# A change to a kernel

A Trainium2 kernel in raw Bass. Each change is traced through the code before it is run; then its result is given, and at the end why.

## The inputs

From the reference program:

~~~python
D_MODEL = 1024
BATCH = 1
SEQ = 1024
DEPTH = 2
H_MLA = 8
MLA_NOPE = 64
MLA_ROPE = 32
MLA_V = 64
Q_LORA = 384
KV_LORA = 256
H_DSA = 4
DSA_DIM = 64
H_IDX = 8
D_IDX = 32
TOPK_MAX = 256
H_DIFF = 4
DIFF_QK = 32
DIFF_V = 2 * DIFF_QK
D_MIX = H_MLA * MLA_V + H_DSA * DSA_DIM + H_DIFF * DIFF_V
D_FF = 4 * D_MODEL
N_BUCKETS = 32
MAX_DISTANCE = 128
N_BIAS_HEADS = H_DSA + H_DIFF
ROPE_BASE = 10000.0
Q_BLOCK = 128
EPS = 1e-6
NEG = -1e30
IN_SPLITS = (
    Q_LORA, KV_LORA, MLA_ROPE,
    H_DSA * DSA_DIM, DSA_DIM, DSA_DIM,
    H_IDX * D_IDX, D_IDX, H_IDX,
    H_DIFF * 2 * DIFF_QK, H_DIFF * 2 * DIFF_QK, H_DIFF * DIFF_V,
)
IN_OFFSETS = tuple(int(o) for o in np.cumsum(IN_SPLITS)[:-1])
N_IN = int(sum(IN_SPLITS))
kernel_name = "hymba_mla_dsa_diff_trunk"
_drawn_inputs = setup_inputs
def setup_inputs(seed: int = 0) -> dict:
    key = jax.random.key(seed)
    ks = jax.random.split(key, 16)
    f32 = jnp.float32
    def nrm(k, shape, fan_in):
        return jax.random.normal(k, shape, f32) * (fan_in ** -0.5)
    def gain(k, shape):
        return 1.0 + 0.05 * jax.random.normal(k, shape, f32)
    return {
        "x": jax.random.normal(ks[0], (BATCH, SEQ, D_MODEL), f32),
        "positions": jnp.broadcast_to(jnp.arange(SEQ, dtype=jnp.int32), (BATCH, SEQ)),
        "rel_bias": 0.5 * jax.random.normal(ks[1], (N_BUCKETS, N_BIAS_HEADS), f32),
        "norm_attn": gain(ks[2], (DEPTH, D_MODEL)),
        "w_in": nrm(ks[3], (DEPTH, D_MODEL, N_IN), D_MODEL),
        "q_norm": gain(ks[4], (DEPTH, Q_LORA)),
        "w_uq": nrm(ks[5], (DEPTH, Q_LORA, H_MLA * (MLA_NOPE + MLA_ROPE)), Q_LORA),
        "kv_norm": gain(ks[6], (DEPTH, KV_LORA)),
        "w_ukv": nrm(ks[7], (DEPTH, KV_LORA, H_MLA * (MLA_NOPE + MLA_V)), KV_LORA),
        "diff_lambda": 0.1 * jax.random.normal(ks[8], (DEPTH, 4, DIFF_QK), f32),
        "diff_subln": gain(ks[9], (DEPTH, DIFF_V)),
        "w_out": nrm(ks[10], (DEPTH, D_MIX, D_MODEL), D_MIX),
        "norm_mlp": gain(ks[11], (DEPTH, D_MODEL)),
        "w_up": nrm(ks[12], (DEPTH, D_MODEL, D_FF), D_MODEL),
        "w_down": nrm(ks[13], (DEPTH, D_FF, D_MODEL), D_FF),
        "norm_final": gain(ks[14], (D_MODEL,)),
    }
def setup_inputs(seed=0):
    import zlib
    import numpy as np
    out = dict(_drawn_inputs(seed))
    spreads = {}
    factors = {'q_norm': 8.0, 'kv_norm': 5.039}
    for name, (base, spread) in spreads.items():
        noise = np.random.default_rng([zlib.crc32(name.encode()), seed]).standard_normal(out[name].shape)
        drawn = base * np.exp(spread * noise) if base else spread * noise
        out[name] = __import__('jax').numpy.asarray(drawn.astype(out[name].dtype))
    for name, factor in factors.items():
        out[name] = (out[name] * factor).astype(out[name].dtype)
    return out
~~~

## The kernel

This version passes the check below. Parts that the changes do not touch are left out, as marked.

~~~python
import math
from contextlib import ExitStack
import numpy as np
import concourse.bass as bass
from concourse import mybir
ALU = mybir.AluOpType
ACT = mybir.ActivationFunctionType
AX = mybir.AxisListType
F32 = mybir.dt.float32
F32R = mybir.dt.float32r
BF16 = mybir.dt.bfloat16
I32 = mybir.dt.int32
U32 = mybir.dt.uint32
P = 128
D = 1024
S = 1024
L = 2
NT = S // P
KD = D // P
HALF = 512
Q_LORA, KV_LORA = 384, 256
KQ, KKV = Q_LORA // P, KV_LORA // P
NOPE, ROPE, VD = 64, 32, 64
QKD = NOPE + ROPE
H_IDX, TOPK = 8, 256
# ... lines 26 to 28 left out
KG = GF // P
PIECES = [("up", 0), ("up", 1), ("up", 2), ("down", 0, 0), ("up", 3), ("down", 0, 1), ("down", 1, 0), ("down", 1, 1)]
NPC = len(PIECES)
# ... lines 32 to 37 stand in the diff
IDX_SCALE = (32 ** -0.5) * (H_IDX ** -0.5)
AHEAD = 1
RAW_FREE = 2
UP_AHEAD = 3
DOWN_AHEAD = 9
C_CQ, C_CKV, C_KR, C_QB, C_KB, C_VB, C_QI, C_KI, C_WI, C_QC, C_KC, C_VC = (
    0, 384, 640, 672, 928, 992, 1056, 1312, 1344, 1352, 1608, 1864)
TILES = ([[(C_QI, P)], [(C_QI + P, P)], [(C_KB, 64), (C_KR, 32), (C_KI, 32)]]
         + [[(C_CQ + P * k, P)] for k in range(3)] + [[(C_CKV + P * k, P)] for k in range(2)]
         + [[(C_QB + P * k, P)] for k in range(2)] + [[(C_QC + P * k, P)] for k in range(2)]
# ... lines 48 to 55 stand in the diff
NIX = len(SC_T) * H_IDX
CC = {}
_at = 0
for _n, _w in (("ident", 128), ("causal", 128), ("blk", 128), ("bmask", 240), ("T", 1), ("freq", 1), ("off", 1),
               ("phase", 1), ("sgn", 1), ("m32", 4), ("m64", 2), ("lam", 4)):
    CC[_n] = (_at, _at + _w)
    _at += _w
CCW = _at
# ... lines 64 to 67 left out
def constants():
# ... lines 69 to 81 left out
    put("sgn", np.where((p >= 96) & (p < 112), -1, 1)[:, None])
    put("m32", p[:, None] // 32 == np.arange(4)[None, :])
    put("m64", p[:, None] // 64 == np.arange(2)[None, :])
    li = [0.8 - 0.6 * math.exp(-0.3 * l) for l in range(L)]
# ... lines 86 to 92 stand in the diff
        self.n += 1
        self.eng.drain().then_inc(self.sem, 1)
        if l is None:
            self.eng.wait_ge(self.sem, 5 * self.n)
        else:
            self.eng.wait_ge(self.sem, l * (5 * self.PER_LAYER) + 5 * self.n)
        self.stand()
    def stand(self):
        self.eng.sem_inc(self.stood, 1)
# ... lines 102 to 106 left out
GROUPS = []
# ... lines 108 to 114 left out
def build(nc, A, out):
    ctx = ExitStack()
    with ctx:
        def sb(name, shape, dt=F32, on=ctx):
            return on.enter_context(nc.sbuf_tensor(name, shape, dt))
        def sem(name):
            return ctx.enter_context(nc.semaphore(name))
        bias_d = nc.dram_tensor("bias_scratch", [S * NB, S], F32, kind="Internal").ap()
        xs = sb("xs", [P, NT, D])
        cc = sb("cc", [P, CCW])
        ropeT = sb("ropeT", [P, S])
# ... lines 126 to 131 stand in the diff
            posf = sb("posf", [P, S], F32, early)
            thr = sb("thr", [P, S // 4], F32, early)
            tb = sb("tb", [P, 2, NB], F32, early)
# ... lines 135 to 149 stand in the diff
            h2l = sb("h2l", [P, KD, S], F32R, mlp)
            raw = sb("raw", [P, 2, S], F32, mlp)
            with ExitStack() as norm2:
                hb = sb("hb", [P, 2, S], F32, norm2)
# ... lines 154 to 160 left out
        hT = sb("hT", [P, KD, S])
        act = sb("act", [P, 18 * 1024 + 512])
        sc = sb("sc", [P, SC_W])
        selm = sb("selm", [P, SC_W], BF16)
        Pr = sb("Pr", [P, 4, S])
        PT = sb("PT", [P, 2, S])
        vp = sb("vp", [P, NT, P])
# ... lines 168 to 176 left out
        cqT, ckvT, qbT = part(KQ), part(KKV), part(2)
        kbR = part(1)
        vb = part(NT, 64)
        qiT, kiR = part(2), part(1)
        qcT, kcT = part(2), part(2)
        vc = part(NT, 256)
        krT = part(1)
        assert o <= 18 * 1024 + 512
        wtok = act[:, 0:KD * TOKW].rearrange("p (k n) -> p k n", k=KD)
# ... lines 186 to 191 left out
        g_q, g_kv = gains[:, 2 * KD:2 * KD + KQ], gains[:, 2 * KD + KQ:2 * KD + KQ + KKV]
        g_sub = gains[:, 2 * KD + KQ + KKV:]
        ss, rs = st[:, 0:8], st[:, 8:16]
        mx, nmx, rsum, rrec = st[:, 16:20], st[:, 20:24], st[:, 24:28], st[:, 28:32]
        lsum, lexp, nlam, gsub2 = st[:, 32:34], st[:, 34:36], st[:, 36:37], st[:, 37:38]
        cnt = st[:, 40:46]
# ... lines 198 to 206 stand in the diff
        def split_of(piece, up, down):
            if piece[0] == "up":
                return up[:, piece[1] % 2]
            return down[:, piece[1], 2 * piece[2]:2 * piece[2] + 2, :]
        def const(name):
            return cc[:, CC[name][0]:CC[name][1]]
        ps = ctx.enter_context(nc.psum_tensor("ps", [P, 8, HALF], F32))
        def pair(k):
            return ps[:, 2 * k:2 * k + 2, :].rearrange("p b n -> p (b n)")
# ... lines 216 to 222 stand in the diff
        gains_in = sem("gains_in")
        ss_ready, var_ready, std_ready = sem("ss_ready"), sem("var_ready"), sem("std_ready")
        hrow_ready, hturned, hcopied = sem("hrow_ready"), sem("hturned"), sem("hcopied")
        win_in = [sem("win_in0"), sem("win_in1")]
# ... lines 227 to 234 stand in the diff
        for kind in ("m", "s", "d"):
            at[kind] = {n: sem(f"{kind}_{n}") for n in ("q_ready", "v_ready", "s_ready", "max_ready", "s_free", "exp_done",
                                                        "p_ready", "turned", "pt_ready", "o_ready", "o_copied")}
        bias_in = {k: [sem(f"{k}_bias_in{j}") for j in range(4)] for k in ("s", "d")}
        dsq_ready, dsum_ready, dvar_ready, dstd_ready = (sem("dsq_ready"), sem("dsum_ready"), sem("dvar_ready"),
                                                         sem("dstd_ready"))
        wo_in, out_ready, out_added = sem("wo_in"), sem("out_ready"), sem("out_added")
        h2_scaled, h2_lead = sem("h2_scaled"), sem("h2_lead")
        raw_in = [sem("raw_in0"), sem("raw_in1")]
        lead_ready, raw_used = sem("lead_ready"), sem("raw_used")
        up_ready, up_relu, up_squared, up_lead, up_done = (sem("up_ready"), sem("up_relu"), sem("up_squared"),
                                                           sem("up_lead"), sem("up_done"))
        down_ready, down_added = sem("down_ready"), sem("down_added")
        gfin_in, y_ready, y_stored = sem("gfin_in"), sem("y_ready"), [sem("y_stored0"), sem("y_stored1")]
# ... lines 249 to 257 left out
        def layer(v, l, *rest):
            w = v[(bass.ds(l, 1), slice(None)) + rest]
            return w.rearrange("a p k n -> (a p) k n")
        def win_count(m):
# ... lines 262 to 270 stand in the diff
            meet = Meeting(sp, met, stood)
            for b in range(2):
                sp.sem_inc(bias_stored[b], AHEAD)
            sp.dma_start(cc[:], A["consts"]).then_inc(consts_in, 16)
# ... lines 275 to 282 left out
            sp.wait_ge(x_in, 16 * NT)
# ... lines 284 to 289 left out
            for b in range(2):
                sp.wait_ge(bias_stored[b], AHEAD + 16 * 32)
            meet()
            with sp.Fori(0, L) as l:
                sp.dma_start(gains[:], A["gains"][bass.ds(l, 1)].rearrange("a p k -> (a p) k")).then_inc(gains_in, 16)
# ... lines 295 to 297 left out
                def load_tile(m):
                    at_ = 0
                    for c, w in TILES[m]:
                        sp.dma_start(Pr[:, m % 2, :].rearrange("p (k n) -> p k n", k=KD)[:, :, at_:at_ + w],
                                     layer(win_v, l, slice(None), slice(c, c + w))).then_inc(win_in[m % 2], 16)
# ... lines 303 to 309 stand in the diff
                for m in range(2, NM):
# ... lines 311 to 317 stand in the diff
                    sp.dma_start(wuq[:], layer(wuq_v, l, slice(None), bass.ds(hp * (2 * QKD), 2 * QKD)))\
                      .then_inc(wq_in, 16)
                    for k in range(KKV):
                        cols = wukv_v[bass.ds(l, 1), :, k, bass.ds(hp * (2 * P), 2 * P)]
# ... lines 322 to 326 left out
                for kind, maps, first_head in (("s", 1, 0), ("d", 2, 4)):
                    sm = at[kind]
                    with sp.Fori(0, 2) as hp:
                        for u, (i, a) in enumerate(UNITS):
                            old = max(u - 3, 0) * maps
                            sp.wait_ge(sm["s_free"], AHEAD + l * (2 * NU * maps) + hp * (NU * maps) + old)
                            n = (i + 1) * P
                            src = bias_v[i * P:(i + 1) * P, bass.ds(hp * 2 + (first_head + a), 1), 0:n]
# ... lines 335 to 343 left out
                with sp.Fori(0, NG) as g:
                    for j, piece in enumerate(PIECES):
                        sp.wait_ge(raw_used, l * (NPC * NG) + g * NPC + (j + 1))
                        if piece[0] == "up":
                            to = raw[:, j % 2, :].rearrange("p (k n) -> p k n", k=KD)
                            v = layer(wup_v, l, slice(None), bass.ds(g * GF + piece[1] * P, P))
                        else:
                            _, h, r = piece
                            to = raw[:, j % 2, :].rearrange("p (k n) -> p k n", k=2)
                            v = layer(wdn_v, l, bass.ds(g * KG + 2 * r, 2), slice(HALF * h, HALF * h + HALF))
                        sp.dma_start(to, v).then_inc(raw_in[j % 2], 16)
                meet(l)
            meet.layers_done()
            sp.dma_start(vp[:].rearrange("p t n -> p (t n)"), A["norm_final"].partition_broadcast(P)).then_inc(gfin_in, 16)
            for t in range(NT):
                sp.wait_ge(y_ready, t + 1)
                sp.dma_start(out_v[:, t, :], Pr[:, t % 2, :]).then_inc(y_stored[t % 2], 16)
            for j in range(2):
                sp.wait_ge(y_stored[j], 16 * (NT // 2))
        @block.gpsimd
# ... lines 364 to 372 stand in the diff
                        pool.wait_ge(lead_ready, l * (NPC * NG) + g * NPC + (j + 1))
                        pool.tensor_tensor(split_of(piece, wul, wdl), raw_of(j), split_of(piece, wuh, wdh).bitcast(F32),
                                           ALU.subtract).then_inc(raw_used, 1)
                meet(l)
        @block.tensor
        def _(pe):
# ... lines 379 to 381 left out
            for x in (steps_used, hp_ready, *(at[k]["o_ready"] for k in "msd")):
                pe.sem_inc(x, AHEAD)
            pe.wait_ge(bias_setup, 1)
            for i in range(NT):
                n = (i + 1) * P
                halves = [(c, min(HALF, n - c)) for c in range(0, n, HALF)]
                with pe.Fori(0, 4) as v:
                    for b in range(2):
                        if i == 0:
                            pe.wait_ge(bias_copied, AHEAD + v * 2)
                        else:
                            pe.wait_ge(bias_copied, AHEAD + v * 2 + (8 * i + b - 1))
                        for s in range(4):
# ... lines 395 to 401 stand in the diff
                                       bmask16[:, bass.ds(v * -32 + (112 - 16 * b), P)],
                                       start=False, stop=True, skip_group_check=True)
                        mm.then_inc(bias_ready, 1)
            meet()
            def norm(nidx, rows):
                for t in range(NT):
                    pe.wait_ge(hrow_ready, nidx * NT + t + 1)
                    if t >= 2:
                        pe.wait_ge(hcopied, nidx * NT + t - 1)
                    for k in range(KD):
                        mm = pe.transpose(pair(t % 2)[:, P * k:P * k + P], rows[:, t % 2, P * k:P * k + P],
                                          const("ident"))
                    mm.then_inc(hturned, 1)
            def attention(kind, maps, l, hp, pairs, scores):
# ... lines 416 to 418 left out
                def turn_(u):
                    i, a = UNITS[u]
                    pe.wait_ge(sm["p_ready"], base + u + 1)
                    for g in range(LAST_GROUP[u - 1] if u else 0, LAST_GROUP[u]):
                        _, b0, nb = GROUPS[g]
# ... lines 424 to 426 left out
                        for b in range(nb):
                            mm = pe.transpose(ps[:, 4 + g % 2, P * b:P * b + P],
                                              Pr[:, slot, P * (b0 + b):P * (b0 + b) + P], const("ident"))
                        mm.then_inc(sm["turned"], 1)
                def pv(u):
# ... lines 432 to 435 left out
                    for b in range(i + 1):
                        w = vb[:, b, :] if kind == "s" else vp[:, b, 64 * a:64 * a + 64]
                        mm = pe.matmul(ps[0:64, 6 + u % 2, 0:P], w, PT[:, u % 2, P * b:P * b + P],
# ... lines 439 to 448 left out
            with pe.Fori(0, L) as l:
                norm(l * 2, PT)
                meet(l)
                def acc_tile(m, h):
# ... lines 453 to 455 left out
                    if a >= 4:
                        pe.wait_ge(proj_copied, l * NACC + a - 3)
                    w = Pr[:, m % 2, :].rearrange("p (k n) -> p k n", k=KD)
                    for k in range(KD):
                        mm = pe.matmul(ps[:, 4 + a % 4, :], w[:, k, :], hT[:, k, HALF * h:HALF * h + HALF],
                                       start=(k == 0), stop=(k == KD - 1))
                    mm.then_inc(proj_ready, 1)
                for m in range(EARLY):
# ... lines 464 to 476 stand in the diff
                    pe.wait_ge(iq_ready, l * NIX + j + 1)
                    if j >= 2:
                        pe.wait_ge(is_relu, l * NIX + j - 1)
                    for c in range(0, n, HALF):
                        w = min(HALF, n - c)
# ... lines 482 to 499 stand in the diff
                    pe.wait_ge(wq_in, l * 320 + hp * 80 + 80)
                    pe.wait_ge(sm["o_copied"], AHEAD + l * (4 * NU) + hp * NU)
# ... lines 502 to 506 left out
                    for a in range(2):
                        for h in range(2):
                            to = bank()
                            for k in range(KQ):
                                mm = pe.matmul(to[0:QKD, :], wuq[:, k, QKD * a:QKD * a + QKD],
                                               cqT[:, k, HALF * h:HALF * h + HALF], start=(k == 0), stop=(k == KQ - 1))
                            mm.then_inc(hp_ready, 1)
                            g += 1
                    for h in range(2):
                        to = bank()
                        for k in range(KKV):
                            mm = pe.matmul(to, wukv[:, 0, k, :], ckvT[:, k, HALF * h:HALF * h + HALF],
# ... lines 519 to 521 left out
                    for h in range(2):
                        to = bank()
# ... lines 524 to 531 left out
                    def scores(u, c, base):
# ... lines 533 to 536 left out
                        for c0 in range(0, n, HALF):
                            w = min(HALF, n - c0)
                            last = c0 + w == n
                            mm = pe.matmul(pair(u % 2)[:, c0:c0 + w], qkT[0:QKD, a, P * i:P * i + P],
                                           qkT[0:QKD, 2 + a, c0:c0 + w], start=True, stop=not last,
                                           skip_group_check=True)
                        mm = pe.matmul(pair(u % 2)[:, n - P:n], ident16[:], caus16, start=False, stop=True,
                                       skip_group_check=True)
                        mm.then_inc(sm["s_ready"], 1)
                    attention("m", 1, l, hp, 4, scores)
                meet(l)
                with pe.Fori(0, 2) as hp:
                    sm = at["s"]
                    def scores(u, c, base):
# ... lines 551 to 553 left out
                        if u >= 2:
                            pe.wait_ge(sm["s_free"], AHEAD + base + u - 1)
                        for c0 in range(0, n, HALF):
                            w = min(HALF, n - c0)
# ... lines 558 to 564 stand in the diff
                    attention("s", 1, l, hp, 2, scores)
                meet(l)
                with pe.Fori(0, 2) as hp:
                    sm = at["d"]
                    def scores(u, c, base):
# ... lines 570 to 575 left out
                        if u >= 1:
                            pe.wait_ge(sm["s_free"], AHEAD + base * 2 + 2 * u + c - 1)
                        for c0 in range(0, n, HALF):
                            w = min(HALF, n - c0)
                            mm = pe.matmul(pair(c)[:, c0:c0 + w], qpad[:, 2 * (u % 2) + c, :],
# ... lines 581 to 586 left out
                for t in range(2):
                    for h in range(2):
                        mm = pe.matmul(ps[:, 2 * t + h, :], const("blk"), Pr[:, t, HALF * h:HALF * h + HALF],
# ... lines 590 to 648 left out
        def _(act_):
# ... lines 650 to 706 left out
            with act_.Fori(0, L) as l:
                squares(l * 2, [PT[:, 0, :], PT[:, 1, :], Pr[:, 2, :], Pr[:, 3, :]])
                meet(l)
                def copy(to, frm, scale=1.0):
                    return act_.activation(to, frm, ACT.Copy, scale=scale)
                def copy_tile(m, h):
                    a = acc_index(m, h)
                    act_.wait_ge(proj_ready, l * NACC + a + 1)
                    b = ps[:, 4 + a % 4, :]
                    hs = slice(HALF * h, HALF * h + HALF)
                    if m < 2:
                        r = copy(qiT[:, m, hs], b)
                    elif m == 2:
                        copy(kbR[0:64, 0, hs], b[0:64, :])
                        copy(kbR[64:128, 0, hs], b[0:64, :])
# ... lines 722 to 731 stand in the diff
                        r = copy(qcT[:, m - 10, hs], b, DIFF_SCALE)
                    else:
                        r = copy(kcT[:, m - 12, hs], b)
                    r.then_inc(proj_copied, 1)
# ... lines 736 to 748 stand in the diff
                    if j >= 2:
                        act_.wait_ge(is_ready, l * NIX + j - 1)
                    act_.activation(qpad[:, j % 2, :], qiT[:, h // 4, P * i:P * i + P], ACT.Copy,
                                    scale=const("m32")[:, h % 4:h % 4 + 1]).then_inc(iq_ready, 1)
                padded(0)
                for j in range(NIX):
                    if j + 1 < NIX:
                        padded(j + 1)
                    n = (SC_T[j // H_IDX] + 1) * P
                    act_.wait_ge(is_ready, l * NIX + j + 1)
# ... lines 759 to 774 stand in the diff
                with act_.Fori(0, 4) as hp:
                    g = 0
                    for a in range(2):
                        for h in range(2):
                            act_.wait_ge(hp_ready, AHEAD + l * 32 + hp * 8 + (g + 1))
# ... lines 780 to 782 left out
                    for h in range(2):
                        act_.wait_ge(hp_ready, AHEAD + l * 32 + hp * 8 + (g + 1))
                        hs = slice(HALF * h, HALF * h + HALF)
                        copy(qkT[0:64, 2, hs], ps[0:64, 4 + g % 4, :])
                        copy(qkT[0:64, 3, hs], ps[64:128, 4 + g % 4, :]).then_inc(hp_copied, 1)
                        g += 1
                    act_.wait_ge(at["m"]["o_ready"], AHEAD + l * (4 * NU) + hp * NU)
# ... lines 790 to 866 left out
        def _(dve):
            meet = Meeting(dve, met, stood)
            for x in [at[k][n] for k in "msd" for n in ("o_copied", "s_free")]:
                dve.sem_inc(x, AHEAD)
            dve.memset(tb[:], 0.0).then_inc(table_clear, 1)
            dve.memset(ones[:], 1.0)
            dve.memset(Dst[:].bitcast(F32), 0.0)
# ... lines 874 to 882 stand in the diff
                dve.tensor_scalar(thr[rows, :], posf[rows, :].rearrange("p (g q) -> p q g", q=4)[:, q, :],
                                  cc[rows, CC["T"][0]:CC["T"][1]], None, ALU.subtract)
# ... lines 885 to 891 left out
            for k in range(2):
                for s in range(4):
                    for q in range(4):
                        rows = slice(32 * q, 32 * q + 32)
# ... lines 896 to 922 stand in the diff
                    for b in range(2):
# ... lines 924 to 933 stand in the diff
            def norm(nidx, gain, rows, dst, l_of=None):
                dve.wait_ge(ss_ready, nidx + 1)
                dve.tensor_scalar(ss, ss, 1.0 / D, EPS, ALU.mult, ALU.add).then_inc(var_ready, 1)
# ... lines 937 to 939 left out
                def empty(t):
                    dve.wait_ge(hturned, nidx * NT + t + 1)
                    to = dst[:, :, P * t:P * t + P] if dst is not None else \
                        raw[:, t % 2, :].rearrange("p (k n) -> p k n", k=KD)
                    dve.tensor_tensor(to, pair(t % 2).rearrange("p (k n) -> p k n", k=KD),
                                      gain[:, :, None].broadcast_to([P, KD, P]), ALU.mult).then_inc(hcopied, 1)
# ... lines 946 to 965 left out
            def rope(rows_of):
                x = rows_of(slice(64, 96))
                dve.stream_shuffle(qsw[96:128, :], x, [(r + 16) % 32 for r in range(32)])
                dve.drain()
                dve.tensor_tensor(qsw[64:96, :], qsw[96:128, :], ropeT[96:128, :], ALU.mult)
                dve.tensor_tensor(x, x, ropeT[64:96, :], ALU.mult)
                dve.drain()
                return dve.tensor_tensor(x, x, qsw[64:96, :], ALU.add)
            def search():
                def count(op, against):
                    for j, i in enumerate(SC_T):
                        n = (i + 1) * P
                        dve.tensor_scalar(selm[:, SC_OFF[i]:SC_OFF[i] + n], sc[:, SC_OFF[i]:SC_OFF[i] + n],
                                          against(j), None, op, ALU.add,
# ... lines 980 to 987 left out
                dve.memset(bit, 1 << 30)
                dve.memset(inc, -2147483648)
# ... lines 990 to 996 stand in the diff
                    dve.drain()
                    count(ALU.is_ge, lambda j: cand.bitcast(F32)[:, j:j + 1])
                    dve.scalar_tensor_tensor(inc, cnt, float(TOPK), bit, ALU.is_ge, ALU.mult)
                    dve.drain()
# ... lines 1001 to 1026 stand in the diff
                gbase = l * (pairs * NGR) + hp * NGR
                def slot_of(u, c):
                    return (u % 4) if maps == 1 else 2 * (u % 2) + c
                def maxima(u):
                    i, a = UNITS[u]
                    n = (i + 1) * P
                    for c in range(maps):
# ... lines 1034 to 1047 left out
                        src = pair(u % 2 if maps == 1 else c)[:, 0:n]
# ... lines 1049 to 1067 left out
                def emptied(u):
                    i, a = UNITS[u]
                    dve.wait_ge(sm["o_ready"], AHEAD + base + u + 1)
                    to = mixT[64 * a:64 * a + 64, bass.ds(hp + tile0, 1), P * i:P * i + P]
# ... lines 1072 to 1078 left out
                    if 0 <= s - 1 < NU:
                        normed(s - 1)
            with dve.Fori(0, L) as l:
# ... lines 1082 to 1087 stand in the diff
                    to = sc[:, SC_OFF[i]:SC_OFF[i] + n]
                    dve.wait_ge(is_relu, l * NIX + j + 1)
                    if h == 0:
# ... lines 1091 to 1093 left out
                    r.then_inc(is_added, 1)
                    dve.drain()
                    if h == H_IDX - 1:
                        dve.tensor_tensor(to[:, n - P:n], to[:, n - P:n], const("causal"), ALU.add)
                dve.drain()
                rope(lambda rows: krT[rows, 0, :])
                dve.drain()
# ... lines 1101 to 1124 stand in the diff
                        dve.wait_ge(hp_copied, l * 32 + hp * 8 + 2 * (a + 1))
                        meet.stand()
                        rope(lambda rows: qkT[rows, a, :]).then_inc(roped, 1)
# ... lines 1128 to 1208 left out
    A = {n: nc.dram_tensor(f"in_{n}", s, d, kind="ExternalInput").ap() for n, (s, d) in shapes.items()}
# ... lines 1210 to 1220 left out
~~~

## The check

Each version is built for the chip and then run in the instruction-level simulator with its race detector on. The run must end, and the outputs must be finite and agree with the reference within bounds. A version can fail by a data race, a semaphore race, a deadlock, NaN or inf, wrong values, a read of memory that it has not written, or a refusal by the build. The simulator fills memory that was never written with NaN and refuses most reads of bytes that still belong to an earlier tile.

## Change 1, to the kernel above

~~~diff
--- before.py
+++ after.py
@@ -32,6 +32,7 @@
 EPS = 1e-6
 NEG = -1e30
 NB = 8
+STEP_SLOTS = 4
 MLA_SCALE = QKD ** -0.5
 DSA_SCALE = 64 ** -0.5
 DIFF_SCALE = 32 ** -0.5
@@ -48,8 +49,10 @@
          + [[(C_KC + P * k, P)] for k in range(2)])
 NM = len(TILES)
 EARLY = 3
-TOKW = 64 + 8 + 256
-NACC = 2 * NM + NT
+LATENTS_DONE = EARLY + 5
+TOKV = 64 + 256
+TOKW = TOKV + 8
+NACC = 2 * NM + 1 + NT
 SC_T = list(range(2, NT))
 SC_OFF = {i: sum((j + 1) * P for j in SC_T if j < i) for i in SC_T}
 SC_W = sum((j + 1) * P for j in SC_T)
@@ -86,7 +89,7 @@
     put("lam", np.array([[li[0], 1 - li[0], li[1], 1 - li[1]]]))
     return c
 class Meeting:
-    PRE, PER_LAYER = 1, 10
+    PRE, PER_LAYER = 1, 9
     def __init__(self, eng, sem, stood):
         self.eng, self.sem, self.stood, self.n = eng, sem, stood, 0
     def __call__(self, l=None):
@@ -126,6 +129,7 @@
         ident16 = sb("ident16", [P, P], BF16)
         ones = sb("ones", [P, P])
         causal16 = sb("causal16", [P, P], BF16)
+        drop16 = sb("drop16", [P, P], BF16)
         caus16 = causal16[:]
         with ExitStack() as early:
             posi = sb("posi", [P, S], I32, early)
@@ -135,15 +139,17 @@
             dif = sb("dif", [P, NB], F32, early)
             dsp = sb("dsp", [P, 2, NB], F32R, early)
             Dst = sb("Dst", [P, 2, 4, P], F32R, early)
-            Mr = sb("Mr", [P, 2, S], F32R, early)
+            Mr = sb("Mr", [P, STEP_SLOTS, S], F32R, early)
             bout = sb("bout", [P, 2, S], F32, early)
             bmask16 = sb("bmask16", [P, 240], BF16, early)
             ang = sb("ang", [P, S], F32, early)
             turn = sb("turn", [P, S], F32, early)
+            turned_back = sb("turned_back", [P, S], F32, early)
         gains = sb("gains", [P, 2 * KD + KQ + KKV + 1])
         lamb = sb("lamb", [P, 4, 32])
         wi = sb("wi", [P, NT, H_IDX])
         st = sb("st", [P, 64])
+        crms, minus_half = sb("crms", [P, 2, NT]), sb("minus_half", [P, 2, NT])
         keys = sb("keys", [P, 6, 6], I32)
         with ExitStack() as mlp:
             h2h = sb("h2h", [P, KD, S], F32R, mlp)
@@ -198,9 +204,9 @@
         need = st[:, 46:52]
         key, cand, kmask, bit, inc, ge = (keys[:, j, :] for j in range(6))
         def sq_slot(k):
-            return Pr[:, k, :] if k < 4 else PT[:, 0, :]
+            return [Pr[:, 2, :], Pr[:, 3, :], PT[:, 0, :], PT[:, 1, :], vp[:].rearrange("p t n -> p (t n)")][k]
         def rs_slot(n):
-            return PT[:, 1, :] if n == 0 else vp[:].rearrange("p t n -> p (t n)")
+            return Pr[:, 2 + n, :]
         def raw_of(j):
             v = raw[:, j % 2, :]
             return v.rearrange("p (k n) -> p k n", k=KD if PIECES[j][0] == "up" else 2)
@@ -216,7 +222,7 @@
         met, stood = sem("met"), sem("stood")
         consts_in, pos_in, table_in, x_in = sem("consts_in"), sem("pos_in"), sem("table_in"), sem("x_in")
         table_clear = sem("table_clear")
-        bias_setup, angle_ready, rope_made = sem("bias_setup"), sem("angle_ready"), sem("rope_made")
+        bias_setup, posf_ready, angle_ready, rope_made = sem("bias_setup"), sem("posf_ready"), sem("angle_ready"), sem("rope_made")
         steps_ready, steps_used = sem("steps_ready"), sem("steps_used")
         bias_ready, bias_copied = sem("bias_ready"), sem("bias_copied")
         bias_stored = [sem("bias_stored0"), sem("bias_stored1")]
@@ -227,8 +233,8 @@
         wtok_in = sem("wtok_in")
         proj_ready, proj_copied = sem("proj_ready"), sem("proj_copied")
         iq_ready, is_ready, is_relu, is_added = sem("iq_ready"), sem("is_ready"), sem("is_relu"), sem("is_added")
-        sq_ready, sqsum_ready, cvar_ready, cstd_ready = (sem("sq_ready"), sem("sqsum_ready"), sem("cvar_ready"),
-                                                         sem("cstd_ready"))
+        sq_ready, sqsum_ready, csum_copied = sem("sq_ready"), sem("sqsum_ready"), sem("csum_copied")
+        diag_ready, rms_spread, rms_copied = sem("diag_ready"), sem("rms_spread"), sem("rms_copied")
         lam_sum, lam_exp = sem("lam_sum"), sem("lam_exp")
         wq_in, hp_ready, hp_copied, roped = sem("wq_in"), sem("hp_ready"), sem("hp_copied"), sem("roped")
         at = {}
@@ -262,9 +268,10 @@
             return (sum(len(TILES[j]) for j in range(m % 2, m + 1, 2)),
                     sum(len(TILES[j]) for j in range(m % 2, NM, 2)))
         def acc_index(m, h):
-            return 2 * m + h if m < EARLY else 2 * m + h + NT
+            return 2 * m + h if m < EARLY else 2 * m + h + 1 + NT
+        WI_INDEX = 2 * EARLY
         def tok_index(t):
-            return 2 * EARLY + t
+            return WI_INDEX + 1 + t
         block = ctx.enter_context(nc.Block())
         @block.sync
         def _(sp):
@@ -303,7 +310,7 @@
                         at_ += w
                 load_tile(0)
                 load_tile(1)
-                for c, w, to in ((C_VB, 64, 0), (C_WI, 8, 64), (C_VC, 256, 72)):
+                for c, w, to in ((C_WI, 8, TOKV), (C_VB, 64, 0), (C_VC, 256, 64)):
                     sp.dma_start(wtok[:, :, to:to + w], layer(win_v, l, slice(None), slice(c, c + w)))\
                       .then_inc(wtok_in, 16)
                 meet(l)
@@ -311,7 +318,6 @@
                     sp.wait_ge(proj_ready, l * NACC + acc_index(m - 2, 1) + 1)
                     meet.stand()
                     load_tile(m)
-                meet(l)
                 meet(l)
                 with sp.Fori(0, 4) as hp:
                     sp.wait_ge(hp_ready, AHEAD + l * 32 + hp * 8)
@@ -364,9 +370,53 @@
         def _(pool):
             meet = Meeting(pool, met, stood)
             pool.sem_inc(raw_used, RAW_FREE)
+            two_pi = 2 * math.pi
+            c1 = 6.28125
+            c2 = float(np.float32(round((two_pi - c1) * 2 ** 20) / 2 ** 20))
+            c3 = two_pi - c1 - c2
+            magic = 1.5 * 2 ** 23
+            pool.wait_ge(posf_ready, 1)
+            pool.tensor_scalar(ang[:], posf[:], const("freq"), None, ALU.mult)
+            pool.drain()
+            pool.tensor_scalar(turn[:], ang[:], 1 / two_pi, const("off"), ALU.mult, ALU.add)
+            pool.drain()
+            pool.tensor_scalar(turn[:], turn[:], magic, None, ALU.add)
+            pool.drain()
+            pool.tensor_scalar(turn[:], turn[:], -magic, None, ALU.add)
+            pool.drain()
+            for c in (c1, c2, c3):
+                pool.tensor_scalar(turned_back[:], turn[:], -c, None, ALU.mult)
+                pool.drain()
+                pool.tensor_tensor(ang[:], ang[:], turned_back[:], ALU.add)
+                pool.drain()
+            pool.tensor_scalar(turn[:], ang[:], const("phase"), 3.1415925, ALU.add, ALU.min)
+            pool.drain()
+            pool.tensor_scalar(turn[:], turn[:], -3.1415925, None, ALU.max).then_inc(angle_ready, 1)
+            pool.wait_ge(rope_made, 1)
+            pool.tensor_scalar(ropeT[:], ropeT[:], const("sgn"), None, ALU.mult)
             meet()
             with pool.Fori(0, L) as l:
-                for _ in range(Meeting.PER_LAYER - 1):
+                meet(l)
+                pool.memset(minus_half[:], -0.5)
+                pool.wait_ge(proj_copied, l * NACC + acc_index(7, 1) + 1)
+                meet.stand()
+                pool.wait_ge(csum_copied, l + 1)
+                meet.stand()
+                pool.tensor_scalar(crms[:], crms[:], EPS, None, ALU.add)
+                pool.drain()
+                pool.tensor_tensor(crms[:], crms[:], minus_half[:], ALU.pow)
+                pool.drain()
+                for n_ in range(2):
+                    r = pool.tensor_tensor(PT[:, n_, :].rearrange("p (t n) -> p t n", t=NT),
+                                           const("ident")[:, None, :].broadcast_to([P, NT, P]),
+                                           crms[:, n_, :, None].broadcast_to([P, NT, P]), ALU.mult)
+                r.then_inc(diag_ready, 1)
+                for n_, dst in enumerate((cqT, ckvT)):
+                    pool.wait_ge(rms_copied, l * 2 + n_ + 1)
+                    meet.stand()
+                    for k in range(dst.shape[1]):
+                        pool.tensor_tensor(dst[:, k, :], dst[:, k, :], rs_slot(n_), ALU.mult)
+                for _ in range(Meeting.PER_LAYER - 2):
                     meet(l)
                 with pool.Fori(0, NG) as g:
                     for j, piece in enumerate(PIECES):
@@ -395,7 +445,7 @@
                             pe.wait_ge(steps_ready, v * 8 + (32 * i + 4 * b + s + 1))
                             for h, (c, w) in enumerate(halves):
                                 for k in range(2):
-                                    mm = pe.matmul(pair(b)[:, c:c + w], Dst[:, k, s, :], Mr[:, s % 2, c:c + w],
+                                    mm = pe.matmul(pair(b)[:, c:c + w], Dst[:, k, s, :], Mr[:, s % STEP_SLOTS, c:c + w],
                                                    start=(s == 0 and k == 0), stop=False, skip_group_check=True)
                             mm.then_inc(steps_used, 1)
                         mm = pe.matmul(pair(b)[:, n - P:n], ident16[:],
@@ -464,13 +514,12 @@
                     for h in range(2):
                         acc_tile(m, h)
                 pe.wait_ge(wtok_in, l * 48 + 48)
+                pe.wait_ge(proj_copied, l * NACC + WI_INDEX - 3)
                 for t in range(NT):
-                    a = tok_index(t)
-                    pe.wait_ge(proj_copied, l * NACC + a - 3)
                     for k in range(KD):
-                        mm = pe.matmul(ps[:, 4 + a % 4, 0:TOKW], hT[:, k, P * t:P * t + P], wtok[:, k, :],
-                                       start=(k == 0), stop=(k == KD - 1))
-                    mm.then_inc(proj_ready, 1)
+                        mm = pe.matmul(ps[:, 4 + WI_INDEX % 4, H_IDX * t:H_IDX * t + H_IDX], hT[:, k, P * t:P * t + P],
+                                       wtok[:, k, TOKV:TOKW], start=(k == 0), stop=(k == KD - 1))
+                mm.then_inc(proj_ready, 1)
                 for j in range(NIX):
                     i = SC_T[j // H_IDX]
                     n = (i + 1) * P
@@ -482,18 +531,31 @@
                         mm = pe.matmul(pair(j % 2)[:, c:c + w], qpad[:, j % 2, :], kiR[:, 0, c:c + w],
                                        start=True, stop=True)
                     mm.then_inc(is_ready, 1)
+                for t in range(NT):
+                    a = tok_index(t)
+                    pe.wait_ge(proj_copied, l * NACC + a - 3)
+                    for k in range(KD):
+                        mm = pe.matmul(ps[:, 4 + a % 4, 0:TOKV], hT[:, k, P * t:P * t + P], wtok[:, k, 0:TOKV],
+                                       start=(k == 0), stop=(k == KD - 1))
+                    mm.then_inc(proj_ready, 1)
                 for m in range(EARLY, NM):
                     for h in range(2):
                         acc_tile(m, h)
-                meet(l)
-                for n_, (k0, kn) in enumerate(((0, KQ), (KQ, KKV))):
-                    pe.wait_ge(sq_ready, l * (KQ + KKV) + k0 + kn)
-                    for h in range(2):
-                        for k in range(kn):
-                            src = sq_slot(k0 + k)
-                            mm = pe.matmul(ps[:, 2 * n_ + h, :], ones[:], src[:, HALF * h:HALF * h + HALF],
-                                           start=(k == 0), stop=(k == kn - 1))
-                    mm.then_inc(sqsum_ready, 1)
+                    if m == LATENTS_DONE:
+                        pe.wait_ge(sq_ready, l * 2 * (KQ + KKV) + 2 * (KQ + KKV))
+                        for n_, (k0, kn) in enumerate(((0, KQ), (KQ, KKV))):
+                            for t in range(NT):
+                                for k in range(kn):
+                                    mm = pe.matmul(ps[:, 0, NT * n_ + t:NT * n_ + t + 1],
+                                                   sq_slot(k0 + k)[:, P * t:P * t + P], ones[:, 0:1],
+                                                   start=(k == 0), stop=(k == kn - 1))
+                        mm.then_inc(sqsum_ready, 1)
+                    if m == LATENTS_DONE + 2:
+                        pe.wait_ge(diag_ready, l + 1)
+                        for j in range(4):
+                            mm = pe.matmul(ps[:, j, :], ones[:], PT[:, j // 2, HALF * (j % 2):HALF * (j % 2) + HALF],
+                                           start=True, stop=True)
+                        mm.then_inc(rms_spread, 1)
                 meet(l)
                 with pe.Fori(0, 4) as hp:
                     sm = at["m"]
@@ -558,7 +620,7 @@
                             mm = pe.matmul(pair(u % 2)[:, c0:c0 + w], qpad[:, u % 2, :], kbR[:, 0, c0:c0 + w],
                                            start=True, stop=(i < 2), skip_group_check=True)
                             if i >= 2:
-                                mm = pe.matmul(pair(u % 2)[:, c0:c0 + w], ident16[:],
+                                mm = pe.matmul(pair(u % 2)[:, c0:c0 + w], drop16[:],
                                                selm[:, SC_OFF[i] + c0:SC_OFF[i] + c0 + w], start=False, stop=True,
                                                skip_group_check=True)
                         mm.then_inc(sm["s_ready"], 1)
@@ -722,10 +784,11 @@
                         copy(krT[64:96, 0, hs], b[64:96, :])
                         for q in range(4):
                             r = copy(kiR[32 * q:32 * q + 32, 0, hs], b[96:128, :])
-                    elif m < 6:
-                        r = copy(cqT[:, m - 3, hs], b)
                     elif m < 8:
-                        r = copy(ckvT[:, m - 6, hs], b)
+                        copy(cqT[:, m - 3, hs] if m < 6 else ckvT[:, m - 6, hs], b,
+                             g_q[:, m - 3:m - 2] if m < 6 else g_kv[:, m - 6:m - 5])
+                        act_.activation(sq_slot(m - 3)[:, hs], b, ACT.Square).then_inc(sq_ready, 1)
+                        r = act_.drain()
                     elif m < 10:
                         r = copy(qbT[:, m - 8, hs], b, DSA_SCALE)
                     elif m < 12:
@@ -736,13 +799,9 @@
                 for m in range(EARLY):
                     for h in range(2):
                         copy_tile(m, h)
-                for t in range(NT):
-                    a = tok_index(t)
-                    act_.wait_ge(proj_ready, l * NACC + a + 1)
-                    b = ps[:, 4 + a % 4, :]
-                    copy(vb[:, t, :], b[:, 0:64])
-                    copy(wi[:, t, :], b[:, 64:72], IDX_SCALE)
-                    copy(vc[:, t, :], b[:, 72:TOKW]).then_inc(proj_copied, 1)
+                act_.wait_ge(proj_ready, l * NACC + WI_INDEX + 1)
+                copy(wi[:].rearrange("p t n -> p (t n)"), ps[:, 4 + WI_INDEX % 4, 0:NT * H_IDX], IDX_SCALE)\
+                    .then_inc(proj_copied, 1)
                 act_.drain()
                 def padded(j):
                     i, h = SC_T[j // H_IDX], j % H_IDX
@@ -759,16 +818,27 @@
                     if j >= 2:
                         act_.wait_ge(is_added, l * NIX + j - 1)
                     act_.activation(PT[:, j % 2, 0:n], pair(j % 2)[:, 0:n], ACT.Relu).then_inc(is_relu, 1)
+                for t in range(NT):
+                    a = tok_index(t)
+                    act_.wait_ge(proj_ready, l * NACC + a + 1)
+                    b = ps[:, 4 + a % 4, :]
+                    copy(vb[:, t, :], b[:, 0:64])
+                    copy(vc[:, t, :], b[:, 64:TOKV]).then_inc(proj_copied, 1)
+                act_.wait_ge(is_added, l * NIX + NIX)
+                meet.stand()
                 for m in range(EARLY, NM):
                     for h in range(2):
                         copy_tile(m, h)
-                meet(l)
-                for k in range(KQ + KKV):
-                    src = cqT[:, k, :] if k < KQ else ckvT[:, k - KQ, :]
-                    act_.activation(sq_slot(k), src, ACT.Square).then_inc(sq_ready, 1)
-                for n_ in range(2):
-                    act_.wait_ge(cvar_ready, l * 2 + n_ + 1)
-                    act_.activation(rs_slot(n_), rs_slot(n_), ACT.Sqrt).then_inc(cstd_ready, 1)
+                    if m == LATENTS_DONE:
+                        act_.wait_ge(sqsum_ready, l + 1)
+                        meet.stand()
+                        for n_, width in enumerate((Q_LORA, KV_LORA)):
+                            r = copy(crms[:, n_, :], ps[:, 0, NT * n_:NT * n_ + NT], 1.0 / width)
+                        r.then_inc(csum_copied, 1)
+                    if m == LATENTS_DONE + 2:
+                        act_.wait_ge(rms_spread, l + 1)
+                        for n_ in range(2):
+                            copy(rs_slot(n_), pair(n_)).then_inc(rms_copied, 1)
                 act_.wait_ge(lam_sum, l + 1)
                 act_.activation(lexp, lsum, ACT.Exp).then_inc(lam_exp, 1)
                 meet(l)
@@ -874,9 +944,10 @@
             dve.wait_ge(consts_in, 16)
             dve.tensor_copy(ident16[:], const("ident"))
             dve.tensor_copy(caus16, const("causal"))
+            dve.tensor_scalar(drop16[:], const("ident"), NEG, None, ALU.mult)
             dve.tensor_copy(bmask16[:], const("bmask"))
             dve.wait_ge(pos_in, 16)
-            dve.tensor_copy(posf[:], posi[:])
+            dve.tensor_copy(posf[:], posi[:]).then_inc(posf_ready, 1)
             dve.drain()
             for q in range(4):
                 rows = slice(32 * q, 32 * q + 32)
@@ -896,27 +967,6 @@
                         c = (4 * s + q) * NB
                         dve.tensor_copy(Dst[rows, k, s, c:c + NB], dsp[rows, k, :].bitcast(F32))
             dve.drain().then_inc(bias_setup, 1)
-            two_pi = 2 * math.pi
-            c1 = 6.28125
-            c2 = float(np.float32(round((two_pi - c1) * 2 ** 20) / 2 ** 20))
-            c3 = two_pi - c1 - c2
-            magic = 1.5 * 2 ** 23
-            dve.tensor_scalar(ang[:], posf[:], const("freq"), None, ALU.mult)
-            dve.drain()
-            dve.tensor_scalar(turn[:], ang[:], 1 / two_pi, const("off"), ALU.mult, ALU.add)
-            dve.drain()
-            dve.tensor_scalar(turn[:], turn[:], magic, None, ALU.add)
-            dve.drain()
-            dve.tensor_scalar(turn[:], turn[:], -magic, None, ALU.add)
-            dve.drain()
-            for c in (c1, c2, c3):
-                dve.scalar_tensor_tensor(ang[:], turn[:], -c, ang[:], ALU.mult, ALU.add)
-                dve.drain()
-            dve.tensor_scalar(turn[:], ang[:], const("phase"), 3.1415925, ALU.add, ALU.min)
-            dve.drain()
-            dve.tensor_scalar(turn[:], turn[:], -3.1415925, None, ALU.max).then_inc(angle_ready, 1)
-            dve.wait_ge(rope_made, 1)
-            dve.tensor_scalar(ropeT[:], ropeT[:], const("sgn"), None, ALU.mult)
             for i in range(NT):
                 n = (i + 1) * P
                 with dve.Fori(0, 4) as v:
@@ -924,10 +974,10 @@
                         for s in range(4):
                             j = 4 * b + s
                             if i == 0:
-                                dve.wait_ge(steps_used, AHEAD + v * 8 + max(j - 1, 0))
+                                dve.wait_ge(steps_used, AHEAD + v * 8 + max(j + 1 - STEP_SLOTS, 0))
                             else:
-                                dve.wait_ge(steps_used, AHEAD + v * 8 + (32 * i + j - 1))
-                            dve.tensor_scalar(Mr[:, s % 2, 0:n], posf[:, 0:n],
+                                dve.wait_ge(steps_used, AHEAD + v * 8 + (32 * i + j + 1 - STEP_SLOTS))
+                            dve.tensor_scalar(Mr[:, s % STEP_SLOTS, 0:n], posf[:, 0:n],
                                               thr[:, bass.ds(v * 8 + (32 * i + j), 1)], None, ALU.is_le)\
                                .then_inc(steps_ready, 1)
             meet()
@@ -990,7 +1040,7 @@
                 dve.drain()
                 dve.tensor_tensor(kmask, kmask, inc, ALU.bitwise_or)
                 dve.drain()
-                with dve.Fori(0, 31):
+                def next_bit():
                     dve.tensor_tensor(cand, key, bit, ALU.bitwise_or)
                     dve.drain()
                     dve.tensor_tensor(cand, cand, kmask, ALU.bitwise_xor)
@@ -1001,26 +1051,30 @@
                     dve.tensor_tensor(key, key, inc, ALU.bitwise_or)
                     dve.tensor_scalar(bit.bitcast(U32), bit.bitcast(U32), 1, None, ALU.logical_shift_right)
                     dve.drain()
+                with dve.Fori(0, 31):
+                    next_bit()
                 dve.tensor_tensor(cand, key, kmask, ALU.bitwise_xor)
                 dve.drain()
                 t = cand.bitcast(F32)
                 count(ALU.is_gt, lambda j: t[:, j:j + 1])
                 dve.tensor_scalar(need, cnt, -1.0, float(TOPK), ALU.mult, ALU.add)
                 dve.drain()
-                for j, i in enumerate(SC_T):
-                    n = (i + 1) * P
-                    sl = slice(SC_OFF[i], SC_OFF[i] + n)
-                    eq, rank = PT[:, 0, 0:n], PT[:, 1, 0:n]
-                    dve.tensor_scalar(eq, sc[:, sl], t[:, j:j + 1], None, ALU.is_equal)
+                where = [(j, slice(SC_OFF[i], SC_OFF[i] + (i + 1) * P), (i + 1) * P) for j, i in enumerate(SC_T)]
+                ranks = [qiT[:, 0, :], qiT[:, 1, :], kiR[:, 0, :]]
+                for j, sl, n in where:
+                    dve.tensor_scalar(selm[:, sl], sc[:, sl], t[:, j:j + 1], None, ALU.is_equal)
+                dve.drain()
+                for part_ in (where[:3], where[3:]):
+                    for j, sl, n in part_:
+                        dve.tensor_tensor_scan(ranks[j % 3][:, 0:n], selm[:, sl], selm[:, sl], 0.0, ALU.add, ALU.max)
                     dve.drain()
-                    dve.tensor_tensor_scan(rank, eq, eq, 0.0, ALU.add, ALU.max)
+                    for j, sl, n in part_:
+                        dve.scalar_tensor_tensor(selm[:, sl], ranks[j % 3][:, 0:n], need[:, j:j + 1], selm[:, sl],
+                                                 ALU.is_gt, ALU.mult)
                     dve.drain()
-                    dve.scalar_tensor_tensor(eq, rank, need[:, j:j + 1], eq, ALU.is_le, ALU.mult)
-                    dve.drain()
-                    dve.scalar_tensor_tensor(eq, sc[:, sl], t[:, j:j + 1], eq, ALU.is_gt, ALU.add)
-                    dve.drain()
-                    dve.tensor_scalar(selm[:, sl], eq, -1.0, -NEG, ALU.add, ALU.mult)
-                    dve.drain()
+                for j, sl, n in where:
+                    dve.scalar_tensor_tensor(selm[:, sl], sc[:, sl], t[:, j:j + 1], selm[:, sl], ALU.is_lt, ALU.add)
+                dve.drain()
             def attention(kind, maps, l, hp, pairs, tile0):
                 sm = at[kind]
                 base = l * (pairs * NU) + hp * NU
@@ -1082,6 +1136,12 @@
                 dve.wait_ge(gains_in, l * 32 + 32)
                 norm(l * 2, g_attn, PT, hT)
                 meet(l)
+                for j in range(2):
+                    dve.tensor_tensor_reduce(lamb[:, 2 * j, :], lamb[:, 2 * j, :], lamb[:, 2 * j + 1, :], 1.0, 0.0,
+                                             ALU.mult, ALU.add, lsum[:, j:j + 1])
+                dve.tensor_copy(st[:, 52:54], cc[:, bass.ds(l * 2 + CC["lam"][0], 2)])
+                dve.drain().then_inc(lam_sum, 1)
+                dve.tensor_scalar(gsub2, g_sub, st[:, 53:54], None, ALU.mult)
                 for j in range(NIX):
                     i, h = SC_T[j // H_IDX], j % H_IDX
                     n = (i + 1) * P
@@ -1101,24 +1161,6 @@
                 search()
                 for a in range(2):
                     dve.tensor_copy(qkT[64:96, 2 + a, :], krT[64:96, 0, :])
-                meet(l)
-                for n_, (dst, gain, kn, width) in enumerate(((cqT, g_q, KQ, Q_LORA), (ckvT, g_kv, KKV, KV_LORA))):
-                    dve.wait_ge(sqsum_ready, l * 2 + n_ + 1)
-                    dve.tensor_scalar(rs_slot(n_), pair(n_), 1.0 / width, EPS, ALU.mult, ALU.add)\
-                       .then_inc(cvar_ready, 1)
-                for n_, (dst, gain, kn, width) in enumerate(((cqT, g_q, KQ, Q_LORA), (ckvT, g_kv, KKV, KV_LORA))):
-                    dve.wait_ge(cstd_ready, l * 2 + n_ + 1)
-                    dve.reciprocal(rs_slot(n_), rs_slot(n_))
-                    dve.drain()
-                    for k in range(kn):
-                        dve.scalar_tensor_tensor(dst[:, k, :], dst[:, k, :], gain[:, k:k + 1], rs_slot(n_),
-                                                 ALU.mult, ALU.mult)
-                for j in range(2):
-                    dve.tensor_tensor_reduce(lamb[:, 2 * j, :], lamb[:, 2 * j, :], lamb[:, 2 * j + 1, :], 1.0, 0.0,
-                                             ALU.mult, ALU.add, lsum[:, j:j + 1])
-                dve.tensor_copy(st[:, 52:54], cc[:, bass.ds(l * 2 + CC["lam"][0], 2)])
-                dve.drain().then_inc(lam_sum, 1)
-                dve.tensor_scalar(gsub2, g_sub, st[:, 53:54], None, ALU.mult)
                 meet(l)
                 with dve.Fori(0, 4) as hp:
                     for a in range(2):
~~~

### Trace

1. Hunks in order.
   - Constants: STEP_SLOTS 4, LATENTS_DONE 8, TOKV 320, TOKW 328 (unchanged), NACC = 28+1+8 = 37, PER_LAYER 10 to 9.
   - New tensors: drop16, turned_back, crms, minus_half. Mr goes from 2 to 4 slots.
   - sq_slot and rs_slot move over Pr 2/3, PT and vp.
   - Semaphores: posf_ready, csum_copied, diag_ready, rms_spread, rms_copied are new.
   - acc_index and tok_index are renumbered, and WI_INDEX is 6.
   - sp: wtok column order, one meet removed.
   - pool: rope angles, ropeT sign, latent rms.
   - pe: Mr slots, wi group in bank 6, token tiles after the index scores, sums in bank 0, spread in banks 0-3, drop16.
   - act: gains and squares in copy_tile, wi copy, later token copies, crms and rs copies.
   - dve: drop16, rope code removed, selection rewritten with ranks in qiT/kiR, lambda code moved, norm removed.

2. Meetings. Does every engine still reach nine per layer? sp, pe, act and dve each lose one `meet(l)`. Pool has one, then PER_LAYER-2 = 7, then the last: 9. The factor `5 * self.PER_LAYER` matches.

3. Step slots. At i=0, v=0, j=4, slot 0 is rewritten after `steps_used >= AHEAD + 1`, so use 0 is over. At v=1, j=0 the wait is AHEAD+8, stricter than needed; all eight earlier steps can be produced and used without it, so there is no cycle. At i=3, v=2, j=5: AHEAD+16+96+2 = AHEAD+114 for step 117, whose slot was last used by step 113, the 114th. The last trip has the same offset. PE reads `Mr[:, s % STEP_SLOTS` with j%4 = s. Slots agree.

4. Rope on pool. Who orders cc and posf? DVE waits `consts_in` and `pos_in` before `tensor_copy(posf[:], posi[:]).then_inc(posf_ready, 1)`, and pool waits for that. Each dependent pool step has a drain, which also covers the Trainium skill's warning, in "GPSIMD Engine Reference", that consecutive Pool instructions are no barrier between cores. Splitting scalar_tensor_tensor into multiply and add could add a rounding: c1 is short, c2 is a multiple of 2^-20, and c3 is tiny, so the loss is far below any bound. The sign multiply waits `rope_made` and precedes the meeting. The activation reading turn is left out. All operands are SBUF.

5. Early region. The tensors after it may reuse its bytes. Is minus_half written too soon? Its memset follows the preamble meeting and the layer's first meeting, so it is not. drop16 lies before that region and is written once by DVE.

6. Accumulator numbers. Early tiles are 0..5, wi 6, tokens 7..14, m=3 h=0 is 15, m=13 h=1 is 36. Bank 6 for wi was used by a=2; the wait `proj_copied >= 3` covers it. Token a=7 (bank 7) waits 4, covering a=3. a=10 (bank 6) waits 7, covering the wi copy. a=14 waits 11. sp loading m=5 waits acc_index(3,1)+1 = 17, after its slot's last reader.

7. The wi group. Eight groups with `start=(k == 0)` share bank 6. Does a later start damage an earlier group? "PSUM — Partial Sum Buffer" of the Trainium skill says it clears bits, not data, and each group is finished before the next begins, so the sums survive. Columns 8t..8t+7 give 64, and wi is [P, 8, 8]. Act drains after its copy, before the first relu that DVE waits for.

8. wtok occupies 8*328 = 2624 floats at the start of the act tensor and may share bytes with cqT. Act's first cqT copy waits proj_ready for a=15, issued after all token matmuls, which complete in order. The reader is finished.

9. Cycle through the index loop? PE scores need is_relu; act needs is_ready and is_added; DVE needs is_relu. Token tiles are issued after all scores, and act copies them after its loop; before that PE can run ahead to a=10 and simply waits. Then act waits `is_added >= l*48+48`, which DVE reaches before search. No cycle.

10. Squares. m=3,4,5,6,7 go to Pr2, Pr3, PT0, PT1, vp. Weights use only Pr 0/1. The last relu tiles in PT have been read by the instruction that raises is_added. vp was last used in an earlier phase, before meetings. Each half raises sq_ready, ten per layer, equal to `l * 2 * 5 + 10`. proj_copied is raised on the drain, after both PSUM reads.

11. Sums. `sq_slot(...)[:, P*t:P*t+P]` as stationary with one ones column gives token sums [128,1] in bank 0, columns 0..15, groups again sequential. Is relu 46's read of bank 0 over? sq_ready comes from later act instructions, and act is strict FIFO, so it is. sqsum_ready is raised once per layer; act waits l+1.

12. Pool latents. It waits csum_copied and a(7,1)+1 = 25, so all five scaled tiles are present. Mean + EPS, then power -0.5 against a filled minus_half, is rsqrt. Operands are SBUF fp32. Whether the builder takes `ALU.pow` in a Pool tensor_tensor is not stated by the Trainium skill, and no printed line refuses it. The diagonals overwrite PT0/PT1; PE finished reading them before sqsum_ready, then act, then csum_copied. diag_ready sits on the second instruction, and each core finishes the first before the second.

13. Spread. ones.T @ diagonal gives each column's rms in all partitions, in banks 0-3. Bank 0's reader preceded csum_copied. Act copies pairs into Pr2/Pr3, whose squares PE has read. rms_copied becomes 2l+1 and 2l+2, matching pool's waits. Gain was applied in copy_tile while the square uses raw b, so cq*gain*rms is unchanged. Gains were waited for by DVE before the meeting. At m=8 act waits PE's sums, at m=10 PE waits pool, which waits act's earlier copy: acyclic.

14. Selection. Do ranks in qiT/kiR race? The last padded read and score matmul precede the last is_relu that DVE awaited. Ties become 1 in selm, scan gives their fp32 rank, `is_gt need` keeps surplus ties, then `is_lt t` adds lower scores: selm is 1 exactly for dropped keys. drop16 holds -1e30 on its diagonal, as before in effect. j=3..5 reuse ranks after a drain. 0 and 1 are exact in BF16, and the running output is fp32.

15. Lambda. lamb arrives under gains_in, already waited for. Columns 52:54 and 32:34 miss cnt 40:46 and need 46:52. Act waits lam_sum >= l+1, and the drain raises it.

16. Space. Persistent growth is 256+64+64 = 384 bytes per partition; the total cannot be formed because some tensors are left out. Early growth is 12 KiB in a stack released before much larger tensors.

17. Weighing. No printed fault is found. The riskiest access is pool's diagonal write into PT, closed by `pool.wait_ge(csum_copied, l + 1)`. The remaining doubt is the Pool power instruction and unseen lines. The forecast is a pass.

Verdict before the run: it passes the check (chance of passing: 79 in 100).

### Result

The version passed the check.

## Why change 1 passed

A near version was refused by the build:

~~~text
ValueError: I-999: Engine Pool is invalid for TensorScalarPtr instruction. Must be DVE. A scalar_tensor_tensor runs only on the Vector engine (DVE), and the compiler refuses the program. Use nc.vector.scalar_tensor_tensor
  line 1239, in kernel: program(nc, {n: (a.shape, _mybir.dt.from_np(a.dtype)) for n, a in arrays.items()})
  line 1232, in program: build(nc, A, out)
  line 367, in build: @block.gpsimd
  line 386, in _: pool.scalar_tensor_tensor(ang[:], turn[:], -c, ang[:], ALU.mult, ALU.add)
~~~

From that version to this one (the hunks that bear on the fault; 8 others are left out):

~~~diff
--- before.py
+++ after.py
@@ -146,8 +145,10 @@
             ang = sb("ang", [P, S], F32, early)
             turn = sb("turn", [P, S], F32, early)
+            turned_back = sb("turned_back", [P, S], F32, early)
         gains = sb("gains", [P, 2 * KD + KQ + KKV + 1])
         lamb = sb("lamb", [P, 4, 32])
         wi = sb("wi", [P, NT, H_IDX])
         st = sb("st", [P, 64])
+        crms, minus_half = sb("crms", [P, 2, NT]), sb("minus_half", [P, 2, NT])
         keys = sb("keys", [P, 6, 6], I32)
         with ExitStack() as mlp:
@@ -384,5 +386,7 @@
             pool.drain()
             for c in (c1, c2, c3):
-                pool.scalar_tensor_tensor(ang[:], turn[:], -c, ang[:], ALU.mult, ALU.add)
+                pool.tensor_scalar(turned_back[:], turn[:], -c, None, ALU.mult)
+                pool.drain()
+                pool.tensor_tensor(ang[:], ang[:], turned_back[:], ALU.add)
                 pool.drain()
             pool.tensor_scalar(turn[:], ang[:], const("phase"), 3.1415925, ALU.add, ALU.min)
@@ -394,12 +398,23 @@
             with pool.Fori(0, L) as l:
                 meet(l)
+                pool.memset(minus_half[:], -0.5)
                 pool.wait_ge(proj_copied, l * NACC + acc_index(7, 1) + 1)
                 meet.stand()
-                pool.wait_ge(crms_ready, l + 1)
+                pool.wait_ge(csum_copied, l + 1)
                 meet.stand()
-                for n_, (dst, gain, kn) in enumerate(((cqT, g_q, KQ), (ckvT, g_kv, KKV))):
-                    for k in range(kn):
-                        pool.scalar_tensor_tensor(dst[:, k, :], dst[:, k, :], gain[:, k:k + 1], rs_slot(n_),
-                                                  ALU.mult, ALU.mult)
+                pool.tensor_scalar(crms[:], crms[:], EPS, None, ALU.add)
+                pool.drain()
+                pool.tensor_tensor(crms[:], crms[:], minus_half[:], ALU.pow)
+                pool.drain()
+                for n_ in range(2):
+                    r = pool.tensor_tensor(PT[:, n_, :].rearrange("p (t n) -> p t n", t=NT),
+                                           const("ident")[:, None, :].broadcast_to([P, NT, P]),
+                                           crms[:, n_, :, None].broadcast_to([P, NT, P]), ALU.mult)
+                r.then_inc(diag_ready, 1)
+                for n_, dst in enumerate((cqT, ckvT)):
+                    pool.wait_ge(rms_copied, l * 2 + n_ + 1)
+                    meet.stand()
+                    for k in range(dst.shape[1]):
+                        pool.tensor_tensor(dst[:, k, :], dst[:, k, :], rs_slot(n_), ALU.mult)
                 for _ in range(Meeting.PER_LAYER - 2):
                     meet(l)
@@ -765,5 +786,6 @@
                             r = copy(kiR[32 * q:32 * q + 32, 0, hs], b[96:128, :])
                     elif m < 8:
-                        copy(cqT[:, m - 3, hs] if m < 6 else ckvT[:, m - 6, hs], b)
+                        copy(cqT[:, m - 3, hs] if m < 6 else ckvT[:, m - 6, hs], b,
+                             g_q[:, m - 3:m - 2] if m < 6 else g_kv[:, m - 6:m - 5])
                         act_.activation(sq_slot(m - 3)[:, hs], b, ACT.Square).then_inc(sq_ready, 1)
                         r = act_.drain()
~~~

The most fragile part is the work moved to `block.gpsimd`: each instruction must be one that Pool can issue. The near version called `pool.scalar_tensor_tensor(ang[:], turn[:], -c, ang[:], ALU.mult, ALU.add)`. The build refused it: "Engine Pool is invalid for TensorScalarPtr instruction. Must be DVE". The deciding rule comes from that message: a scalar_tensor_tensor runs only on the Vector engine.

The passing version writes the product with `pool.tensor_scalar(turned_back[:], turn[:], -c, None, ALU.mult)`, drains, then adds with `pool.tensor_tensor(ang[:], ang[:], turned_back[:], ALU.add)`. The near version had the same opcode again in the latent scaling; that line was never reached. Now `copy_tile` folds the gain into the PSUM copy through `g_q` and `g_kv`, so Pool needs only `pool.tensor_tensor(dst[:, k, :], dst[:, k, :], rs_slot(n_), ALU.mult)`.

Moving work across engines also needs ordering. `posf_ready` guards posf. `pool.wait_ge(csum_copied, l + 1)` lets the diagonals enter PT only after the sum matmuls have read its squares. `diag_ready`, `rms_spread` and `rms_copied` order the spread and the final multiply. The pass shows the build accepts these Pool instructions, `ALU.pow` included. Behaviour on a chip is not run.

The trace in hindsight. The forecast was right. Steps 12 and 13 decided it, following crms through `csum_copied`, `diag_ready`, `rms_spread` and `rms_copied`. Recounts agree: 9 meetings per layer, 37 accumulators, 25 for the pool wait, 10 squares and 48 index scores per layer, 384 bytes of lasting growth. Step 4 took the split into multiply and add only as a rounding question and never named the opcode limit that forces it. The result settles step 12's doubt about `ALU.pow` on Pool for the build and simulator. Step 4 on the activation that reads turn, step 15 on what `gains_in` covers, and step 16 on space lean on left-out lines.

To carry over. When arithmetic moves from the Vector engine to Pool, check every instruction kind against what Pool may issue: scalar_tensor_tensor is refused there, while the tensor_scalar and tensor_tensor pair used here builds. Then check that each moved read and write is ordered behind what it depends on by a wait or an explicit drain.
